# A change to a kernel

A Trainium2 kernel in raw Bass. Each change is traced through the code before it is run; then its result is given, and at the end why.

## The inputs

From the reference program:

~~~python
D_MODEL = 1024
BATCH = 1
SEQ = 256
DEPTH = 1
DEC_BATCH = 8
DEC_SEQ = 4
PAST_LEN = 2048
PAGE_SIZE = 128
SSM_WIDTH = D_MODEL // 2
SSM_GROUP = 16
SSM_GROUPS = SSM_WIDTH // SSM_GROUP
SSM_STATE = 64
DT_MIN = 0.001
DT_MAX = 0.1
ATT_WIDTH = D_MODEL // 2
ATT_HEADS = 4
V_DIM = ATT_WIDTH // ATT_HEADS
HEAD_DIM = V_DIM // 2
QK_DIM = 2 * HEAD_DIM
IN_COLS = SSM_WIDTH + 3 * ATT_WIDTH
ROPE_THETA = 10000.0
Q_BLOCK = 128
NEG_INF = -1e30
N_EXPERTS = 32
TOP_K = 4
D_EXPERT = D_MODEL
SWIGLU_LIMIT = 7.0
SWIGLU_ALPHA = 1.702
MOE_BLOCK = 128
NORM_EPS = 1e-6
kernel_name = 'hybrid_s5_diffattn_moe_step'
~~~

The reference program's inputs, by name, type and shape:

~~~text
x_prompt: float32 [1, 256, 1024]
x_sample: float32 [8, 4, 1024]
cache_k: float32 [1, 160, 128, 4, 128]
cache_v: float32 [1, 160, 128, 4, 128]
state_ssm_re: float32 [1, 8, 32, 64]
state_ssm_im: float32 [1, 8, 32, 64]
page_table: int32 [8, 16]
norm_mix_g: float32 [1, 1024]
w_in: float32 [1, 1024, 2048]
ssm_lambda_re: float32 [1, 32, 64]
ssm_lambda_im: float32 [1, 32, 64]
ssm_log_dt: float32 [1, 32]
ssm_b_re: float32 [1, 32, 64, 16]
ssm_b_im: float32 [1, 32, 64, 16]
ssm_c_re: float32 [1, 32, 16, 64]
ssm_c_im: float32 [1, 32, 16, 64]
ssm_d: float32 [1, 32, 16]
ssm_w_glu: float32 [1, 512, 512]
ssm_b_glu: float32 [1, 512]
lambda_q1: float32 [1, 64]
lambda_k1: float32 [1, 64]
lambda_q2: float32 [1, 64]
lambda_k2: float32 [1, 64]
attn_subln_g: float32 [1, 128]
w_branch_ssm: float32 [1, 512, 1024]
w_branch_attn: float32 [1, 512, 1024]
w_gate: float32 [1, 1024, 2048]
b_gate: float32 [1, 2048]
w_out: float32 [1, 1024, 1024]
norm_ffn_g: float32 [1, 1024]
w_router: float32 [1, 1024, 32]
b_router: float32 [1, 32]
w_gate_up: float32 [1, 32, 1024, 2048]
b_gate_up: float32 [1, 32, 2048]
w_down: float32 [1, 32, 1024, 1024]
b_down: float32 [1, 32, 1024]
norm_final_g: float32 [1024]
~~~

## The kernel

This version passes the check below. Parts that the changes do not touch are left out, as marked.

~~~python
import math
from contextlib import ExitStack
import numpy as np
import concourse.bass as bass
from concourse import mybir
ALU = mybir.AluOpType
ACT = mybir.ActivationFunctionType
AX = mybir.AxisListType
F32 = mybir.dt.float32
I32 = mybir.dt.int32
U32 = mybir.dt.uint32
ds = bass.ds
P = 128
D = 1024
KD = D // P
# ... lines 16 to 19 left out
T = SEQ + NSMP
TILES = [(0, 128), (128, 128), (256, 32)]
# ... lines 22 to 24 left out
H = 4
DV = 128
HD = 64
QC = 2 * NS
# ... lines 29 to 32 left out
NE = 32
TOPK = 4
CAP = 64
NOVER = 17
# ... lines 37 to 44 left out
NSLOT = 12
# ... lines 46 to 70 left out
    for t, (t0, n) in enumerate(TILES):
# ... lines 72 to 105 left out
NRAW, NSPLIT = 6, 3
RAW0 = NSLOT - NRAW
POOL_CHUNKS = (3, 6, 11)
def chunk_raw(i):
    return RAW0 + i % NRAW
def chunk_loaded(q, i):
    return (q * 2 + (i // NRAW - (i % NRAW < 4))) * 16 + (_loads[chunk_raw(i)] + 16)
# ... lines 113 to 123 left out
    at, out = 0, {}
# ... lines 125 to 130 left out
DVE_JOB = numbered([("hT", 5), ("vec", 1), ("qkv0", 6), ("prm", 1), ("x0", 1), ("qkv", 3), ("B", 8), ("C", 2), ("y", 4), ("fin", 1),
                    ("qk", 6), ("s", 8), ("oS", 1), ("oT", 3), ("bs", 8), ("ba", 8), ("out", 6), ("h2T", 5), ("lg", 3),
                    ("pos", 3), ("cnt", 1), ("end", 0)])
def build(nc, A):
    with ExitStack() as ctx:
        def sb(name, shape, dt=F32):
            return ctx.enter_context(nc.sbuf_tensor(name, shape, dt))
        def sem(name):
            return ctx.enter_context(nc.semaphore(name))
# ... lines 140 to 143 left out
        ring = sb("ring", [P, NSLOT, 2048])
        arena_at = base()
        arena = sb("arena", [P, 25568])
# ... lines 147 to 150 left out
        def C(name, n=P):
            o, w = CONST_COLS[name]
            return cst[0:n, o:o + w]
        ident, ones = C("ident"), C("ones")
        def at(off, *dims, n=P):
            size = math.prod(dims)
            v = arena[0:n, off:off + size]
            if len(dims) == 1:
                return v
            names = [f"d{i}" for i in range(len(dims))]
            return v.rearrange(f"p ({' '.join(names)}) -> p {' '.join(names)}", **dict(zip(names, dims)))
        hT = at(0, KD, T)
        qz = at(0, H, 2, T)
        h2T = at(0, KD, T)
# ... lines 165 to 211 left out
        ss = ring[0:32, 11, :]
        E = ring[0:32, 10, :]
# ... lines 214 to 239 left out
        slotk = at(R + 1098, 3, 4)
        gk = at(R + 1110, 3, 4)
        nmx = at(R + 1122, 3, 1)
        gsum = at(R + 1125, 3, 1)
        rowf = at(R + 1128, 3, 4)
# ... lines 245 to 251 stand in the diff
        as2 = rounded("act_split", arena_at + 4 * 1024, [P, KD, 2 * CAP])
        sel = rounded("selection", arena_at + 4 * 2048, [P, 3, CAP])
        bias_s = rounded("bias_split", arena_at + 4 * 5376, [64, 3 * D])
        bsg = rounded("bias_of_gate_up", arena_at + 4 * 13568, [64, P])
        bsd = rounded("bias_of_down", arena_at + 4 * 13696, [64, P])
        h2s = rounded("h2_split", arena_at + 4 * I0, [P, 2, 3, D])
        braw = at(8448, 3 * D, n=64)
        guL = at(8448, 2 * D, n=CAP)
# ... lines 260 to 265 stand in the diff
        yS = arena[CAP:P, 10496:10496 + D]
        zeros = yT.rearrange("p c t -> p (c t)")[0:64, 0:D]
        ycomb = ring[:, 0:6, :].rearrange("p s n -> p (s n)").rearrange("p (t k n) -> p t k n", t=3, k=4)
        junk = at(6912, D)
        eight = sb("eight", [P, 3, 8], U32)
        rowi = sb("rowi", [P, 3, 4], U32)
        jobi = sb("jobi", [P, 2 * NOVER + 1], I32)
        jobf = sb("jobf", [P, 2 * NOVER + 1])
# ... lines 274 to 285 left out
        loaded = [sem(f"loaded{s}") for s in range(NSLOT)]
# ... lines 287 to 289 left out
        s_late, s_xagain, s_bias, s_gfin = sem("late_params_in"), sem("x_again_in"), sem("biases_in"), sem("final_gain_in")
        s_kvout, s_out, s_yout = sem("kv_written"), sem("outputs_written"), sem("expert_rows_written")
        act_full, act_done = sem("act_bank_full"), sem("act_bank_emptied")
        dve_full, dve_done = sem("dve_bank_full"), sem("dve_bank_emptied")
        vs, as_, ps = sem("vector_step"), sem("scalar_step"), sem("pool_step")
        s_ssq, s_ssq2, s_gelu = sem("squares_summed"), sem("squares2_summed"), sem("gelu_done")
        s_rowf, s_hsum, s_hrms = sem("row_numbers"), sem("head_squares_summed"), sem("head_rms_ready")
# ... lines 297 to 311 left out
        s_eT, s_eh, s_el, s_pvd, s_oL, s_oS, s_oT, s_do = (
            sem("exps_turned"), sem("exps_high"), sem("exps_low"), sem("sample_pv"), sem("pv_low_copied"), sem("pv_summed"),
            sem("pv_turned"), sem("sample_out"))
        s_ln, s_sg, s_yglu, s_mg = sem("heads_normed"), sem("glu_gate"), sem("glu_done"), sem("merged")
        s_h2, s_xres, s_gexp, s_mask, s_route = (sem("h2_ready"), sem("residual_done"), sem("gate_exps"), sem("mask_ready"),
# ... lines 317 to 322 stand in the diff
                                                             sem("rows_selected"), sem("rows_copied"),
                                                             sem("x_high"), sem("x_split_ready"))
        e_guL, e_sum, e_g, e_u, e_sig, e_m, e_act, e_turn, e_ah, e_as = (
            sem("gate_up_low_copied"), sem("gate_up_summed"), sem("gate_clamped"), sem("up_clamped"), sem("sigmoid_done"),
            sem("gate_times_sigmoid"), sem("activation_ready"), sem("rows_turned"), sem("act_high"), sem("act_split_ready"))
        e_extra = sem("extra_job_done")
        e_yL, e_y, e_out = sem("down_low_copied"), sem("rows_summed"), sem("rows_written")
        c_hi, c_lov, c_lop, c_free = sem("chunk_high"), sem("chunk_low_by_vector"), sem("chunk_low_by_gpsimd"), sem("chunk_used")
        block = ctx.enter_context(nc.Block())
        def slot(name):
            return ring[:, SLOT[name], :]
        def wait_loaded(eng, name, i=0):
            eng.wait_ge(loaded[SLOT[name]], loaded_at(name, i))
# ... lines 336 to 340 left out
        turned_x, turned_a = turned[:, :, 0:CAP], turned[:, :, CAP:]
        def wait_low(eng, q, i):
            pool, n = chunk_low(q, i)
            eng.wait_ge(c_lop if pool else c_lov, n)
        def extra_jobs(eng):
            eng.wait_ge(s_route, 1)
            return eng.value_load(jobi[0:1, 2 * NOVER:2 * NOVER + 1], min_val=0, max_val=NOVER)
# ... lines 348 to 350 left out
        def _(sp):
            def load(name, src, dst=None):
                if free_at(name):
                    sp.wait_ge(freed[SLOT[name]], free_at(name))
                sp.dma_start(slot(name) if dst is None else dst, src).then_inc(loaded[SLOT[name]], 16)
            for t, (t0, n) in enumerate(TILES):
                sp.dma_start(x[0:n, t, :], xin[t]).then_inc(s_x, 16)
            sp.dma_start(pages[:, :], A["page_table"].rearrange("a b -> (a b)").unsqueeze(0)).then_inc(s_pages, 16)
# ... lines 359 to 363 left out
            def pages_of(kind, cache, b):
                for s in range(4):
                    name = f"{kind}{s}"
                    sp.wait_ge(freed[SLOT[name]], free_at(name, b))
                    for j in range(4):
                        page = sp.value_load(pages[0:1, ds(b * NPG + (4 * s + j), 1)], min_val=0, max_val=159)
                        sp.dma_start(ring[:, SLOT[name], j * 512:(j + 1) * 512],
                                     cache[ds(page, 1), :, :].rearrange("o p n -> p (o n)")).then_inc(loaded[SLOT[name]], 16)
# ... lines 372 to 391 left out
            def chunk(q, i, e):
# ... lines 393 to 395 left out
                if i < 8:
                    sp.dma_start(ring[:, s, :], wgu[ds(e, 1), i, :, :].rearrange("o p n -> p (o n)")).then_inc(loaded[s], 16)
                else:
                    sp.dma_start(ring[:, s, :].rearrange("p (k n) -> p k n", k=2),
                                 wdn[ds(e, 1), i - 8, :, :, :].rearrange("o p k n -> p (o k) n")).then_inc(loaded[s], 16)
            def first_chunk(c):
# ... lines 402 to 406 left out
                sp.dma_start(ring[:, s, :], wgu[0, c, :, :]).then_inc(loaded[s], 16)
# ... lines 408 to 414 left out
            for i in range(4):
                s = chunk_raw(i)
                wait_low(sp, NE - 1, i + NRAW)
                sp.dma_start(ring[:, s, :].rearrange("p (k n) -> p k n", k=2), wdn[NE - 1, i, :, :, :]).then_inc(loaded[s], 16)
            extra = extra_jobs(sp)
            with sp.Fori(0, NOVER) as o:
                with sp.If(extra > o):
                    e = sp.value_load(jobi[0:1, ds(o, 1)], min_val=0, max_val=NE - 1)
                    for c in range(12):
# ... lines 424 to 426 left out
                        if c < 8:
                            sp.dma_start(ring[:, s, :], wgu[ds(e, 1), c, :, :].rearrange("o p n -> p (o n)")).then_inc(loaded[s], 16)
                        else:
                            sp.dma_start(ring[:, s, :].rearrange("p (k n) -> p k n", k=2),
                                         wdn[ds(e, 1), c - 8, :, :, :].rearrange("o p k n -> p (o k) n")).then_inc(loaded[s], 16)
                with sp.Else():
                    sp.wait_ge(s_route, 1)
        @block.scalar
        def _(act):
            n_step = [0]
            def step(ins):
                n_step[0] += 1
                ins.then_inc(as_, 1)
                act.wait_ge(as_, n_step[0])
# ... lines 441 to 465 left out
            def rms(t, n, dump, done):
                step(nc.scalar.activation(dump[0:n, :], x[0:n, t, :], ACT.Square, accum_out=sc[0:n, t:t + 1]))
                nc.scalar.activation(sc[0:n, t:t + 1], sc[0:n, t:t + 1], ACT.Sqrt, scale=1.0 / D, bias=epsc[0:n, :]).then_inc(done, 1)
# ... lines 469 to 493 left out
            for i in range(4):
                nc.scalar.activation(uT[:, i, :], job(ACT_JOB["u"] + i)[:, 0:T], ACT.Copy).then_inc(act_done, 1)
            act.wait_ge(s_prm, 1)
            def inputs(ct):
                if ct:
                    act.wait_ge(s_zfree, ct)
                for jj in range(4):
                    for c, z in enumerate((zr, zi)):
                        pz = job(ACT_JOB[f"z{ct}"] + 2 * jj + c)
                        nc.scalar.activation(z[:, jj, 0:SEQ], pz[:, 0:SEQ], ACT.Copy)
                        nc.scalar.activation(z[:, jj, SEQ:W5].rearrange("p (b s) -> p b s", s=NS + 1)[:, :, 1:],
                                             pz[:, SEQ:T].rearrange("p (b s) -> p b s", s=NS), ACT.Copy).then_inc(act_done, 1)
# ... lines 506 to 533 left out
            def p_exp(n):
# ... lines 535 to 540 left out
                nc.scalar.activation(sc[:, 14:15], C("ones")[:, 0:1], ACT.Copy).then_inc(s_pexp, 1)
            p_exp(0)
            for n in range(8):
# ... lines 544 to 546 left out
                nc.scalar.activation(pWT[:, n % 2, 0:w // 128, :],
                                     job(ACT_JOB["wT"] + n)[:, 0:w].rearrange("p (k q) -> p k q", q=P),
                                     ACT.Copy).then_inc(act_done, 1)
            def key_high(i, pg):
# ... lines 551 to 554 left out
                nc.scalar.activation(keyh[:, g % 2, :, (pg % 2) * P:(pg % 2 + 1) * P],
                                     psum[:, pg % 2, :].rearrange("p (h c) -> p h c", h=H), ACT.Copy).then_inc(p_keyh, 1)
            def scores_low(i, b):
                act.wait_ge(s_group, i * (NPG // 2) + (2 * b + 2))
                nc.scalar.activation(ss[:, b * 512:(b + 1) * 512], psum[32:64, 2 + b, :], ACT.Copy).then_inc(s_low, 1)
            def new_low(i):
                act.wait_ge(s_new, i + 1)
                nc.scalar.activation(snw[:, :], psum[32:64, 6, 0:NSMP], ACT.Copy).then_inc(s_low, 1)
# ... lines 563 to 566 left out
            def exps_high(j):
                act.wait_ge(s_eT, j + 1)
                nc.scalar.activation(e2[0:NSMP, NPG, 0:32], psum[0:NSMP, 7, 0:32], ACT.Copy)
                nc.scalar.activation(e2[:, 0:NPG, 0:32], psum[:, 6, :].rearrange("p (g c) -> p g c", g=NPG),
                                     ACT.Copy).then_inc(s_eh, 1)
            def value_high(j, pg):
                if pg % 4 == 0:
                    act.wait_ge(loaded[SLOT[f"V{pg // 4}"]], loaded_at(f"V{pg // 4}", j))
                if pg >= 3:
                    act.wait_ge(p_used, j * NPG + (pg - 2))
                nc.scalar.activation(valh[:, pg % 3, :], ring[:, SLOT[f"V{pg // 4}"], (pg % 4) * 512:(pg % 4 + 1) * 512],
                                     ACT.Copy).then_inc(p_valh, 1)
            def out_low(j):
                act.wait_ge(s_pvd, j + 1)
                nc.scalar.activation(oL, psum[32:64, 7, :], ACT.Copy).then_inc(s_oL, 1)
# ... lines 582 to 607 left out
            act.wait_ge(dve_done, DVE_JOB["s"])
# ... lines 609 to 620 left out
            for t, (t0, n) in enumerate(TILES):
                act.dma_start(x[0:n, t, :], xin[t]).then_inc(s_xagain, 16)
            for i in range(4):
                nc.scalar.activation(sg[:, i, :], job(ACT_JOB["glu"] + i)[:, 0:T], ACT.Sigmoid,
                                     bias=vecT[:, 24 + i:25 + i]).then_inc(act_done, 1)
            for t, (t0, n) in enumerate(TILES):
                act.wait_ge(s_xres, t + 1)
                rms(t, n, junk, s_ssq2)
# ... lines 629 to 634 stand in the diff
            act.wait_ge(s_h2s, 3)
# ... lines 636 to 651 stand in the diff
            def sigm(j):
                act.wait_ge(e_g, j + 1)
                nc.scalar.activation(sig, gg, ACT.Sigmoid, scale=ALPHA).then_inc(e_sig, 1)
            def copy_x(j, shift=0):
                act.wait_ge(e_gath, j + (1 + shift))
                nc.scalar.activation(xa[0:CAP, :].rearrange("p (b n) -> p b n", b=2), psum[0:CAP, 6:8, :], ACT.Copy).then_inc(e_xg, 1)
            def high_x(turn):
                act.wait_ge(e_turn, turn)
                nc.scalar.activation(xs_[:, :, 0:CAP], turned_x, ACT.Copy).then_inc(e_xh, 1)
            def high_a(turn):
                act.wait_ge(e_turn, turn)
                nc.scalar.activation(as2[:, :, 0:CAP], turned_a, ACT.Copy).then_inc(e_ah, 1)
# ... lines 664 to 673 stand in the diff
            copy_x(1)
            for c in range(NSPLIT + 1, 8):
                high(0, 4 + c)
            copy_gu(0, 11)
            high_x(2)
            high(1, 0)
            sigm(0)
            high(1, 1)
            with act.Fori(1, NE) as j:
                high(j, 2)
                high(j, 3)
                copy_x(j + 1)
                for i in (4, 5, 6):
                    high(j, i)
                high_a(j + 2)
                for i in (7, 8, 9, 10):
                    high(j, i)
# ... lines 691 to 693 left out
                high(j, 11)
                sigm(j)
                high(j + 1, 0)
                high(j + 1, 1)
# ... lines 698 to 700 left out
            for i in (2, 3):
                high(NE, i)
            copy_y(NE, 3)
            extra = extra_jobs(act)
            with act.Fori(0, NOVER) as o:
# ... lines 706 to 718 left out
                with act.Else():
                    act.wait_ge(s_route, 1)
# ... lines 721 to 730 left out
        def _(pool):
# ... lines 732 to 735 left out
            pool.dma_start(ydram[NE * CAP:, :].rearrange("(p a) n -> p a n", p=64),
                           zeros.unsqueeze(1).to_broadcast([64, NOVER, D])).then_inc(s_zero, 16)
            pool.wait_ge(s_zero, 16)
            with pool.Fori(0, NB) as j:
                for pg in range(0, NPG, 2):
                    pool.wait_ge(p_valh, j * NPG + (pg + 1))
                    nc.gpsimd.tensor_tensor(vall[:, pg % 3, :], ring[:, SLOT[f"V{pg // 4}"], (pg % 4) * 512:(pg % 4 + 1) * 512],
                                            valh[:, pg % 3, :], ALU.subtract).then_inc(p_vall, 1)
            def low(q, i):
                pool.wait_ge(c_hi, q * 12 + (i - 3))
                nc.gpsimd.tensor_tensor(wlo[:, i % NSPLIT, :], ring[:, chunk_raw(i), :], whi[:, i % NSPLIT, :],
                                        ALU.subtract).then_inc(c_lop, 1)
            def rows_out(j):
                pool.wait_ge(e_y, j + 1)
                pool.dma_start(ydram[ds(j * CAP, CAP), :], yS).then_inc(e_out, 16)
# ... lines 751 to 762 left out
            with pool.Fori(0, NOVER) as o:
                with pool.If(extra > o):
# ... lines 765 to 769 left out
                    pool.sem_inc(e_extra, 1)
                with pool.Else():
                    pool.sem_inc(e_extra, 1)
            pool.wait_ge(e_out, 16 * NE)
            pool.wait_ge(e_extra, NOVER)
            for t, (t0, n) in enumerate(TILES):
                for k in range(TOPK):
                    pool.indirect_dma_start(ycomb[0:n, t, k, :], None, ydram,
                                            bass.IndirectOffsetOnAxis(rowi[0:n, t, k:k + 1], 0),
                                            bounds_check=NJOB * CAP - 1).then_inc(s_gath[t], 16)
        @block.tensor
        def _(pe):
# ... lines 782 to 788 left out
            def dbank():
                i = nd[0]
                nd[0] += 1
                if i >= 3:
                    pe.wait_ge(dve_done, i - 2)
# ... lines 794 to 809 left out
            pe.wait_ge(dve_done, DVE_JOB["qkv0"])
# ... lines 811 to 840 left out
            pe.sem_inc(freed[SLOT["w_in7"]], 1)
# ... lines 842 to 854 left out
            pe.wait_ge(dve_done, DVE_JOB["C"])
# ... lines 856 to 885 left out
            pe.sem_inc(freed[SLOT["w_gate7"]], 1)
            pe.wait_ge(dve_done, DVE_JOB["fin"])
# ... lines 888 to 906 left out
            pe.wait_ge(dve_done, DVE_JOB["s"])
# ... lines 908 to 924 left out
            def keys_turn(i, pg):
                if pg % 4 == 0:
                    pe.wait_ge(loaded[SLOT[f"K{pg // 4}"]], loaded_at(f"K{pg // 4}", i))
# ... lines 928 to 996 left out
            pe.wait_ge(dve_done, DVE_JOB["oS"])
# ... lines 998 to 1027 left out
            for name, src, ready in (("w_bs", yT, 1), ("w_ba", oT, None)):
# ... lines 1029 to 1032 left out
                else:
                    pe.wait_ge(dve_done, DVE_JOB["bs"])
# ... lines 1035 to 1040 left out
            pe.wait_ge(s_mg, 1)
            pe.sem_inc(freed[SLOT["w_glu"]], 1)
            for name in ("w_bs0", "w_bs1", "w_ba0", "w_ba1"):
                pe.sem_inc(freed[SLOT[name]], 1)
# ... lines 1045 to 1054 left out
            pe.wait_ge(dve_done, DVE_JOB["h2T"])
            for i in range(4):
                pe.sem_inc(freed[SLOT[f"w_out{i}"]], 1)
# ... lines 1058 to 1066 left out
            pe.wait_ge(dve_done, DVE_JOB["lg"])
# ... lines 1068 to 1072 left out
            for t, (t0, n) in enumerate(TILES):
# ... lines 1074 to 1077 left out
                mm(b[0:n, 0:NE], C("tri", n)[:, 0:n], mask[0:n, t, :], t == 0, True).then_inc(dve_full, 1)
# ... lines 1079 to 1095 left out
            def products(q, i, out, stat, steps, end=False):
                wait_low(pe, q, i)
                for r in range(steps):
                    for p, w in enumerate((whi, wlo)):
                        for b in range(4 // steps):
                            last = mm(psum[:, out + b, :], stat[:, r, :],
                                      w[:, i % NSPLIT, (r * (4 // steps) + b) * 512:(r * (4 // steps) + b + 1) * 512],
                                      False, end and r == steps - 1 and p == 1)
                last.then_inc(c_free, 1)
            def gate_up(j, chunks, shift=0, ahead=True):
                pe.wait_ge(e_xs, j + (1 + shift))
                pe.wait_ge(e_bg, j + (1 + shift))
                if not isinstance(j, int):
                    pe.wait_ge(e_sum, j)
                for b in range(4):
                    mm(psum[:, b, :], bsg[:, :], bias_s[:, b * 512:(b + 1) * 512], True, False)
                for k, (q, i) in enumerate(chunks):
                    if ahead and k == 2:
                        select(j + 1)
                    if ahead and k == 5:
                        if not isinstance(j, int):
# ... lines 1117 to 1119 left out
            def down(j, chunks):
                pe.wait_ge(e_as, j + 1)
                pe.wait_ge(e_bd, j + 1)
                pe.wait_ge(e_y, j)
                for b in range(2):
                    mm(psum[:, 4 + b, :], bsd[:, :], bias_s[:, (4 + b) * 512:(5 + b) * 512], True, False)
                for k, (q, i) in enumerate(chunks):
# ... lines 1127 to 1135 stand in the diff
                down(j - 1, [(j, i) for i in range(8, 12)])
            pe.wait_ge(e_act, NE)
            turn(NE)
            down(NE - 1, [(NE, i) for i in range(4)])
            extra = extra_jobs(pe)
            with pe.Fori(0, NOVER) as o:
# ... lines 1142 to 1150 left out
                with pe.Else():
                    pe.wait_ge(s_route, 1)
        @block.vector
        def _(v):
            n_step, n_bank = [0], [0]
            def step(ins):
                n_step[0] += 1
                ins.then_inc(vs, 1)
                v.wait_ge(vs, n_step[0])
            def job(stage, i):
                assert DVE_JOB[stage] + i == n_bank[0], (stage, i, n_bank[0])
# ... lines 1162 to 1165 left out
            TT, TS, STT, CP = nc.vector.tensor_tensor, nc.vector.tensor_scalar, nc.vector.scalar_tensor_tensor, nc.vector.tensor_copy
            def bc(ap, axis, shape):
                return ap.unsqueeze(axis).to_broadcast(shape)
# ... lines 1169 to 1171 left out
            for t, (t0, n) in enumerate(TILES):
                v.wait_ge(s_ssq, t + 1)
                inverse(sc[0:n, 3 + t:4 + t], sc[0:n, t:t + 1])
                TS(x[0:n, t, :], x[0:n, t, :], sc[0:n, 3 + t:4 + t], None, ALU.mult).then_inc(s_xn, 1)
            at_h = 0
            for t, (t0, n) in enumerate(TILES):
                for half in range(2 if n == 128 else 1):
                    b = job("hT", at_h)
                    kk = 4 if n == 128 else 8
                    CP(hT[:, 4 * half:4 * half + kk, t0:t0 + n], b[:, 0:kk * n].rearrange("p (k q) -> p k q", k=kk)
                       ).then_inc(dve_done, 1)
                    at_h += 1
            b = job("vec", 0)
            v.wait_ge(dve_done, 5)
            step(CP(vecT[:, :], b[:, 0:32]))
            TT(hT[:, :, :], hT[:, :, :], bc(vecT[:, 0:8], 2, [P, KD, T]), ALU.mult).then_inc(dve_done, 1)
            qt = at(I0 + 4096, 4, 256)
            def rotate(t):
                n = TILES[t][1]
                cs, sn_ = (C(q, n)[:, t * 32:(t + 1) * 32].unsqueeze(1).to_broadcast([n, 8, 32]) for q in ("ropec", "ropes"))
                for c in range(3):
                    b = job("qkv", c) if t == 2 else job("qkv0", 3 * t + c)
                    if c == 2:
                        CP(vt[0:n, t, :], b[0:n, :]).then_inc(dve_done, 1)
# ... lines 1196 to 1205 left out
                    v.sem_inc(dve_done, 1)
# ... lines 1207 to 1213 left out
            TT(prm[:, 1, :], pw[:, 2, :], pw[:, 3, :], ALU.subtract).then_inc(s_fr, 1)
# ... lines 1215 to 1217 left out
            nc.vector.tensor_reduce(sc[:, 6:8], lamv[:, 0:3:2, :], AX.X, ALU.add).then_inc(s_lamd, 1)
# ... lines 1219 to 1243 left out
            v.sem_inc(dve_done, 1)
            b = job("x0", 0)
            CP(x0T[:, :, :, :].rearrange("p c b j -> p c (b j)"), b[:, 0:256].rearrange("p (c r) -> p c r", c=2)).then_inc(dve_done, 1)
# ... lines 1247 to 1259 left out
            v.sem_inc(s_Bpad, 1)
            rotate(2)
            v.wait_ge(vs, n_step[0])
            v.sem_inc(s_kvtok, 1)
            for i in range(8):
                b = job("B", i)
                CP(bbT[:, i // 4, 4 * (i % 4):4 * (i % 4) + 4, :], b.rearrange("p (j q) -> p j q", j=4)).then_inc(dve_done, 1)
            for c in range(2):
# ... lines 1268 to 1274 left out
                ins.then_inc(dve_done, 1)
# ... lines 1276 to 1278 left out
            for ct in range(NCT):
# ... lines 1280 to 1284 left out
                TT(cosT, t2, t4, ALU.subtract).then_inc(s_angT, 1)
# ... lines 1286 to 1292 left out
                if ct:
                    v.wait_ge(dve_full, DVE_JOB["y"] + ct)
# ... lines 1295 to 1308 left out
                v.sem_inc(s_zfree, 1)
                TT(t1, t1, t2, ALU.subtract)
                step(TT(t3, t3, t4, ALU.add))
                v.sem_inc(s_xT5, 1)
# ... lines 1313 to 1324 left out
                v.sem_inc(dve_done, 1)
            v.sem_inc(s_s5, 1)
# ... lines 1327 to 1329 left out
            v.sem_inc(s_fin, 1)
            v.sem_inc(dve_done, 1)
            v.wait_ge(act_full, ACT_JOB["wT"])
            step(nc.vector.memset(qz, 0.0))
            for t, (t0, n) in enumerate(TILES):
                b = job("qk", 2 * t)[:, 0:H * n].rearrange("p (h q) -> p h q", h=H)
                CP(qz[0:64, :, 0, t0:t0 + n], b[0:64])
                CP(qz[64:128, :, 1, t0:t0 + n], b[64:128]).then_inc(dve_done, 1)
                b = job("qk", 2 * t + 1)[:, 0:H * n].rearrange("p (h q) -> p h q", h=H)
                CP(kT[:, :, t0:t0 + n], b).then_inc(dve_done, 1)
            def p_first(n):
# ... lines 1341 to 1344 left out
                v.sem_inc(dve_done, 1)
                step(nc.vector.tensor_reduce(st4[:, n % 2, 0:2], pS[:, n % 2, :, 0:w], AX.X, ALU.max))
                step(TS(st4[:, n % 2, 0:2], st4[:, n % 2, 0:2], -SCALE, None, ALU.mult))
                v.sem_inc(s_nb, 1)
            def p_second(n):
# ... lines 1350 to 1357 left out
                STT(pW[:, n % 2, 0:w], pE[:, n % 2, 1, 0:w], r[:, 1:2], pW[:, n % 2, 0:w], ALU.mult, ALU.add).then_inc(s_w, 1)
            p_first(0)
            for n in range(8):
# ... lines 1361 to 1363 left out
                if n in (4, 7):
                    i = n // 5
                    v.wait_ge(s_pv, 4 * (i + 1))
                    CP(ot[:, i, :], psum[:, 7, :]).then_inc(s_pvr, 1)
            v.wait_ge(s_late, 64)
            step(TS(subg, subg, 1.0 - LAM_INIT, None, ALU.mult))
            def head_norm(t, n):
# ... lines 1371 to 1373 left out
                nc.vector.tensor_reduce(st4[0:n, 0, :], sq, AX.X, ALU.add).then_inc(s_hsum, 1)
# ... lines 1375 to 1377 left out
                TT(o, o, subg[0:n, :].unsqueeze(1).to_broadcast([n, H, DV]), ALU.mult).then_inc(s_ln, 1)
# ... lines 1379 to 1387 left out
            def q_block(i, own):
# ... lines 1389 to 1391 left out
                high, low = (qs[:, o:o + 72 * H].rearrange("p (h c) -> p h c", h=H)[:, :, 0:QC].rearrange(
                    "p h (c s) -> p h c s", c=2) for o in (0, 32))
                own(CP(high, q))
                TT(low, q, high, ALU.subtract).then_inc(s_qb, 1)
            def key_low(i, pg):
                v.wait_ge(p_keyh, i * NPG + (pg + 1))
                place = (slice(None), (pg // 2) % 2, slice(None), slice((pg % 2) * P, (pg % 2 + 1) * P))
                TT(keyl[place], psum[:, pg % 2, :].rearrange("p (h c) -> p h c", h=H), keyh[place], ALU.subtract).then_inc(p_keyl, 1)
            def value_low(j, pg):
                v.wait_ge(p_valh, j * NPG + (pg + 1))
                TT(vall[:, pg % 3, :], ring[:, SLOT[f"V{pg // 4}"], (pg % 4) * 512:(pg % 4 + 1) * 512], valh[:, pg % 3, :],
                   ALU.subtract).then_inc(p_vallv, 1)
# ... lines 1404 to 1409 left out
            def new_sum(i, own):
# ... lines 1411 to 1416 left out
                TS(nbias, mcol, -SCALE, None, ALU.mult).then_inc(s_nbias, 1)
# ... lines 1418 to 1421 left out
            def exps_low(j):
                v.wait_ge(s_eh, j + 1)
                TT(e2[0:NSMP, NPG, 32:64], psum[0:NSMP, 7, 0:32], e2[0:NSMP, NPG, 0:32], ALU.subtract)
                TT(e2[:, 0:NPG, 32:64], psum[:, 6, :].rearrange("p (g c) -> p g c", g=NPG), e2[:, 0:NPG, 0:32],
                   ALU.subtract).then_inc(s_el, 1)
            def out_sum(j, own):
# ... lines 1428 to 1430 left out
                TS(oS, oS, rden, None, ALU.mult).then_inc(s_oS, 1)
            def out_heads(j, own):
                v.wait_ge(s_oT, j + 1)
                own(CP(on.rearrange("p h c s -> p h (c s)"), psum[:, 7, 0:40 * H].rearrange("p (h c) -> p h c", h=H)[:, :, 0:QC]))
                STT(oTs[:, :, ds(j * NS, NS)], on[:, :, 1, :], sc[:, 11:12], on[:, :, 0, :], ALU.mult, ALU.add).then_inc(s_do, 1)
# ... lines 1436 to 1459 left out
            step(TS(qs[:, :], cst[:, 0:72 * H + 32], 0.0, None, ALU.mult))
            step(CP(knh[:, :, :], kT[:, :, SEQ:T]))
            step(CP(vnh[:, :], vt[0:NSMP, 2, :]))
            step(TT(knl[:, :, :], kT[:, :, SEQ:T], knh[:, :, :], ALU.subtract))
            step(TT(vnl[:, :], vt[0:NSMP, 2, :], vnh[:, :], ALU.subtract))
            v.sem_inc(s_newkv, 1)
# ... lines 1466 to 1476 left out
            step(CP(ot[0:NSMP, 2, :], job("oS", 0)[0:NSMP, :]))
            v.sem_inc(dve_done, 1)
            head_norm(2, NSMP)
            for t, (t0, n) in enumerate(TILES):
                CP(oT[:, :, t0:t0 + n], job("oT", t)[:, 0:H * n].rearrange("p (h q) -> p h q", h=H)).then_inc(dve_done, 1)
            v.wait_ge(act_done, ACT_JOB["glu"] + 4)
            TT(yT, yT, sg, ALU.mult).then_inc(s_yglu, 1)
            for i in range(KD):
                TT(mg[:, i, :], gates[:, i, :], job("bs", i)[:, 0:T], ALU.mult).then_inc(dve_done, 1)
            for i in range(KD):
                step(TT(tmp, gates[:, KD + i, :], job("ba", i)[:, 0:T], ALU.mult))
                v.sem_inc(dve_done, 1)
                step(TT(mg[:, i, :], mg[:, i, :], tmp, ALU.add))
            v.sem_inc(s_mg, 1)
            v.wait_ge(s_xagain, 48)
            for t, (t0, n) in enumerate(TILES):
                for half in range(2):
                    xx = x[0:n, t, half * 512:(half + 1) * 512]
# ... lines 1495 to 1500 stand in the diff
                step(STT(h2[0:n, t, :], x[0:n, t, :], sc[0:n, 3:4], gvec[0:n, :], ALU.mult, ALU.mult))
                v.sem_inc(s_h2, 1)
            for t, (t0, n) in enumerate(TILES):
                v.wait_ge(s_h2h, t + 1)
                TT(h2s[0:n, 1, t, :], h2[0:n, t, :], h2s[0:n, 0, t, :], ALU.subtract).then_inc(s_h2s, 1)
            at_h = 0
            for t, (t0, n) in enumerate(TILES):
                for half in range(2 if n == 128 else 1):
                    kk = 4 if n == 128 else 8
# ... lines 1510 to 1515 stand in the diff
                step(nc.vector.max(mx8[0:n, t, :], lg[0:n, t, :]))
                step(nc.vector.max_index(eight[0:n, t, :], mx8[0:n, t, :], lg[0:n, t, :]))
                TS(nmx[0:n, t, :], mx8[0:n, t, 0:1], -1.0, None, ALU.mult).then_inc(s_nmx, 1)
                step(CP(idxf[0:n, t, :], eight[0:n, t, 0:TOPK]))
                step(TT(oneh[0:n, t], C("iota", n)[:, 0:NE].unsqueeze(1).to_broadcast([n, TOPK, NE]),
                        bc(idxf[0:n, t, :], 2, [n, TOPK, NE]), ALU.is_equal))
                step(nc.vector.tensor_reduce(mask[0:n, t, :], oneh[0:n, t].rearrange("p k e -> p e k"), AX.X, ALU.add))
                v.sem_inc(s_mask, 1)
            for t, (t0, n) in enumerate(TILES):
                v.wait_ge(s_gexp, t + 1)
                step(nc.vector.reciprocal(gsum[0:n, t, :], gsum[0:n, t, :]))
                TS(gk[0:n, t, :], gk[0:n, t, :], gsum[0:n, t, :], None, ALU.mult)
            for t, (t0, n) in enumerate(TILES):
                b = job("pos", t)[0:n, 0:NE]
                step(STT(posm[0:n, t, 0:NE], b, 1.0, mask[0:n, t, :], ALU.add, ALU.mult))
                TS(posm[0:n, t, 0:NE], posm[0:n, t, 0:NE], -1.0, None, ALU.add)
                nc.vector.memset(posm[0:n, t, NE:NE + 2], -1.0)
                step(TT(tk[0:n, t], oneh[0:n, t], b.unsqueeze(1).to_broadcast([n, TOPK, NE]), ALU.mult))
                v.sem_inc(dve_done, 1)
# ... lines 1535 to 1556 stand in the diff
                step(STT(basek[0:n, t, :], basek[0:n, t, :], float(NE - 1), idxf[0:n, t, :], ALU.add, ALU.subtract))
                step(TT(basek[0:n, t, :], basek[0:n, t, :], big[0:n, t, :], ALU.mult))
# ... lines 1559 to 1569 stand in the diff
                for s, (t0, n) in enumerate(TILES):
                    if t is None:
                        ins = TS(sel[0:n, s, :], C("iota", n), posm[0:n, s, ds(e, 1)], None, ALU.is_equal)
                    else:
                        ins = TS(sel[0:n, s, :], C("iota", n), C("tile0", n)[:, ds(t, 1)], posm[0:n, s, ds(e, 1)],
                                 ALU.add, ALU.is_equal)
# ... lines 1576 to 1586 stand in the diff
                   ALU.add).then_inc(e_sum, 1)
                v.wait_ge(e_sum, j + 1)
                TS(gg, gus[:, 0::2], LIMIT, None, ALU.min).then_inc(e_g, 1)
                TS(uu, gus[:, 1::2], LIMIT, -LIMIT, ALU.min, ALU.max).then_inc(e_u, 1)
            def activate(j):
# ... lines 1592 to 1595 left out
                STT(xa[CAP:P, :], uu, 1.0, gg, ALU.add, ALU.mult).then_inc(e_act, 1)
            def low_x(j, shift=0):
                v.wait_ge(e_xh, j + (1 + shift))
                TT(xs_[:, :, CAP:], turned_x, xs_[:, :, 0:CAP], ALU.subtract).then_inc(e_xs, 1)
            def low_a(j):
                v.wait_ge(e_ah, j + 1)
                TT(as2[:, :, CAP:], turned_a, as2[:, :, 0:CAP], ALU.subtract).then_inc(e_as, 1)
            def sum_y(j):
                v.wait_ge(e_yL, j + 1)
                v.wait_ge(e_out, j * 16)
                TT(yS.rearrange("p (b n) -> p b n", b=2), psum[0:CAP, 4:6, :], yL.rearrange("p (b n) -> p b n", b=2),
# ... lines 1607 to 1629 stand in the diff
                select(j + 2, j + 2)
                low(j, 6)
                low_a(j - 1)
                for i in (7, 8, 9, 10):
                    low(j, i)
# ... lines 1635 to 1637 left out
                low(j, 11)
                activate(j)
                low(j + 1, 0)
                low(j + 1, 1)
# ... lines 1642 to 1644 left out
            for i in (2, 3):
                low(NE, i)
            sum_y(NE - 1)
            most = extra_jobs(v)
            with v.Fori(0, NOVER) as o:
                with v.If(most > o):
                    j = v.snap(o + NE)
                    e = v.value_load(jobi[0:1, ds(o, 1)], min_val=0, max_val=NE - 1)
                    t = v.value_load(jobi[0:1, ds(o + NOVER, 1)], min_val=0, max_val=4)
# ... lines 1654 to 1657 left out
                    for c in range(12):
# ... lines 1659 to 1662 left out
                        low(o + (NE + (c + 4) // 12), (c + 4) % 12)
                    sum_y(j)
                with v.Else():
                    v.wait_ge(s_route, 1)
            for t, (t0, n) in enumerate(TILES):
# ... lines 1668 to 1670 left out
                v.sem_inc(s_comb, 1)
            v.wait_ge(s_gfin, 16)
            for t, (t0, n) in enumerate(TILES):
# ... lines 1674 to 1676 left out
                v.sem_inc(s_ynorm, 1)
# ... lines 1678 to 1698 left out
~~~

## The check

Each version is built for the chip and then run in the instruction-level simulator with its race detector on. The run must end, and the outputs must be finite and agree with the reference within bounds. A version can fail by a data race, a semaphore race, a deadlock, NaN or inf, wrong values, a read of memory that it has not written, or a refusal by the build. The simulator fills memory that was never written with NaN and refuses most reads of bytes that still belong to an earlier tile.

## Change 1, to the kernel above

~~~diff
--- before.py
+++ after.py
@@ -245,7 +245,6 @@
         big = at(R + 1140, 3, 4)
         basek = at(R + 1152, 3, 4)
         cnt = at(R + 1164, 6, NE)
-        ytab = at(5376, NOVER, NE)
         whi = rounded("w_high", ring_at, [P, NSPLIT, 2048])
         wlo = rounded("w_low", ring_at + NSPLIT * 8192, [P, NSPLIT, 2048])
         xs_ = rounded("x_split", arena_at, [P, KD, 2 * CAP])
@@ -260,6 +259,7 @@
         sig = at(8448, D, n=CAP)
         xa = at(8448 + D, D)
         gus = at(10496, 2 * D, n=CAP)
+        ytab = at(10496, NOVER, NE)
         yL = at(10496, D, n=CAP)
         gg = at(12544, D, n=CAP)
         uu = at(K0 + 2176, D, n=CAP)
@@ -317,6 +317,7 @@
                                                  sem("routing_ready"))
         s_nmx = sem("router_max")
         s_comb, s_gath = sem("combined"), [sem(f"rows_gathered{t}") for t in range(3)]
+        s_bhigh = sem("bias_high_done")
         s_zero, s_h2h, s_h2s, s_bsplit = (sem("rows_zeroed"), sem("h2_high"), sem("h2_split_done"), sem("bias_split_done"))
         s_tab = sem("job_table_step")
         e_sel, e_bg, e_bd, e_gath, e_xg, e_xh, e_xs = (sem("selection_ready"), sem("gate_bias_row_ready"), sem("down_bias_row_ready"),
@@ -629,6 +630,15 @@
             for t, (t0, n) in enumerate(TILES):
                 act.wait_ge(s_h2, t + 1)
                 nc.scalar.activation(h2s[0:n, 0, t, :], h2[0:n, t, :], ACT.Copy).then_inc(s_h2h, 1)
+            def high(q, i):
+                act.wait_ge(loaded[chunk_raw(i)], chunk_loaded(q, i))
+                if not (isinstance(q, int) and q * 12 + i < 4 + NSPLIT):
+                    act.wait_ge(c_free, q * 12 + (i - 3 - NSPLIT))
+                nc.scalar.activation(whi[:, i % NSPLIT, :], ring[:, chunk_raw(i), :], ACT.Copy).then_inc(c_hi, 1)
+            act.wait_ge(s_mg, 1)
+            act.wait_ge(dve_done, DVE_JOB["h2T"])
+            for c in range(NSPLIT):
+                high(0, 4 + c)
             act.wait_ge(s_h2, 3)
             act.dma_start(gvec, A["norm_final_g"].partition_broadcast(P)).then_inc(s_gfin, 16)
             act.wait_ge(dve_done, DVE_JOB["lg"])
@@ -636,16 +646,13 @@
             for half in range(2):
                 act.dma_start(braw[32 * half:32 * half + 32, 0:2 * D], A["b_gate_up"][0]).then_inc(s_bias, 16)
                 act.dma_start(braw[32 * half:32 * half + 32, 2 * D:3 * D], A["b_down"][0]).then_inc(s_bias, 16)
+            act.wait_ge(s_bias, 64)
+            nc.scalar.activation(bias_s[:, :], braw, ACT.Copy).then_inc(s_bhigh, 1)
             for t, (t0, n) in enumerate(TILES):
                 act.wait_ge(s_nmx, t + 1)
                 step(nc.scalar.activation(gk[0:n, t, :], mx8[0:n, t, 0:TOPK], ACT.Exp, bias=nmx[0:n, t, :],
                                           accum_out=gsum[0:n, t, :]))
                 nc.scalar.activation(sc[:, 14:15], C("ones")[:, 0:1], ACT.Copy).then_inc(s_gexp, 1)
-            def high(q, i):
-                act.wait_ge(loaded[chunk_raw(i)], chunk_loaded(q, i))
-                if not (isinstance(q, int) and q * 12 + i < 4 + NSPLIT):
-                    act.wait_ge(c_free, q * 12 + (i - 3 - NSPLIT))
-                nc.scalar.activation(whi[:, i % NSPLIT, :], ring[:, chunk_raw(i), :], ACT.Copy).then_inc(c_hi, 1)
             def copy_gu(q, i):
                 act.wait_ge(c_free, chunk_used(q, i))
                 nc.scalar.activation(guL.rearrange("p (b n) -> p b n", b=4), psum[CAP:P, 0:4, :], ACT.Copy).then_inc(e_guL, 1)
@@ -664,10 +671,6 @@
             def copy_y(q, i):
                 act.wait_ge(c_free, chunk_used(q, i))
                 nc.scalar.activation(yL.rearrange("p (b n) -> p b n", b=2), psum[CAP:P, 4:6, :], ACT.Copy).then_inc(e_yL, 1)
-            act.wait_ge(s_mg, 1)
-            act.wait_ge(dve_done, DVE_JOB["h2T"])
-            for c in range(NSPLIT):
-                high(0, 4 + c)
             copy_x(0)
             high_x(1)
             high(0, 4 + NSPLIT)
@@ -1127,9 +1130,9 @@
                     products(q, i, 4, as2[:, 2 * k:2 * k + 2, :], 2, k == 3)
             pe.wait_ge(act_done, ACT_JOB["end"])
             pe.wait_ge(dve_done, DVE_JOB["end"])
-            pe.wait_ge(s_bsplit, 1)
             select(0)
             turn(0)
+            pe.wait_ge(s_bsplit, 1)
             gate_up(0, [(0, 4 + c) for c in range(8)])
             with pe.Fori(1, NE) as j:
                 gate_up(j, [(j, i) for i in range(8)])
@@ -1495,6 +1498,11 @@
                     step(TT(xx, xx, job("out", 2 * t + half)[0:n, :], ALU.add))
                     v.sem_inc(dve_done, 1)
                 v.sem_inc(s_xres, 1)
+            def low(q, i):
+                if i in POOL_CHUNKS:
+                    return
+                v.wait_ge(c_hi, q * 12 + (i - 3))
+                TT(wlo[:, i % NSPLIT, :], ring[:, chunk_raw(i), :], whi[:, i % NSPLIT, :], ALU.subtract).then_inc(c_lov, 1)
             for t, (t0, n) in enumerate(TILES):
                 v.wait_ge(s_ssq2, t + 1)
                 inverse(sc[0:n, 3:4], sc[0:n, t:t + 1])
@@ -1510,6 +1518,8 @@
                     CP(h2T[:, 4 * half:4 * half + kk, t0:t0 + n],
                        job("h2T", at_h)[:, 0:kk * n].rearrange("p (k q) -> p k q", k=kk)).then_inc(dve_done, 1)
                     at_h += 1
+            for c in range(NSPLIT):
+                low(0, 4 + c)
             for t, (t0, n) in enumerate(TILES):
                 step(TT(lg[0:n, t, :], job("lg", t)[0:n, 0:NE], brt[0:n, :], ALU.add))
                 v.sem_inc(dve_done, 1)
@@ -1535,22 +1545,24 @@
                 step(nc.vector.tensor_reduce(slotk[0:n, t, :], tk[0:n, t], AX.X, ALU.add))
             step(CP(cnt[:, 0, :], job("cnt", 0)[:, 0:NE]))
             v.sem_inc(dve_done, 1)
-            step(TS(cnt[:, 1, :], cnt[:, 0, :], float(CAP), None, ALU.is_gt))
-            for m in range(2, 5):
-                step(STT(cnt[:, 1, :], cnt[:, 0, :], float(m * CAP), cnt[:, 1, :], ALU.is_gt, ALU.add))
-            step(nc.vector.tensor_tensor_scan(cnt[:, 2, :], C("ones")[:, 0:NE], cnt[:, 1, :], 0.0, ALU.mult, ALU.add))
-            step(TT(cnt[:, 3, :], cnt[:, 2, :], cnt[:, 1, :], ALU.subtract))
-            jobs, full = C("jobs"), [P, NOVER, NE]
-            step(TT(ytab, bc(jobs, 2, full), cnt[:, 2, :].unsqueeze(1).to_broadcast(full), ALU.is_ge))
-            step(nc.vector.tensor_reduce(jobf[:, 0:NOVER], ytab, AX.X, ALU.add))
-            step(TT(ytab, ytab, cnt[:, 1, :].unsqueeze(1).to_broadcast(full), ALU.mult))
-            step(nc.vector.tensor_reduce(jobf[:, NOVER:2 * NOVER], ytab, AX.X, ALU.add))
-            step(TT(jobf[:, NOVER:2 * NOVER], jobs, jobf[:, NOVER:2 * NOVER], ALU.subtract))
-            step(TS(jobf[:, NOVER:2 * NOVER], jobf[:, NOVER:2 * NOVER], 1.0, 4.0, ALU.add, ALU.min))
-            step(TS(jobf[:, 0:NOVER], jobf[:, 0:NOVER], NE - 1.0, None, ALU.min))
-            step(CP(jobf[:, 2 * NOVER:2 * NOVER + 1], cnt[:, 2, NE - 1:NE]))
-            step(CP(jobi[:, :], jobf[:, :]))
-            for t, (t0, n) in enumerate(TILES):
+            def job_table():
+                step(TS(cnt[:, 1, :], cnt[:, 0, :], float(CAP), None, ALU.is_gt))
+                for m in range(2, 5):
+                    step(STT(cnt[:, 1, :], cnt[:, 0, :], float(m * CAP), cnt[:, 1, :], ALU.is_gt, ALU.add))
+                step(nc.vector.tensor_tensor_scan(cnt[:, 2, :], C("ones")[:, 0:NE], cnt[:, 1, :], 0.0, ALU.mult, ALU.add))
+                step(TT(cnt[:, 3, :], cnt[:, 2, :], cnt[:, 1, :], ALU.subtract))
+                jobs, full = C("jobs"), [P, NOVER, NE]
+                step(TT(ytab, bc(jobs, 2, full), cnt[:, 2, :].unsqueeze(1).to_broadcast(full), ALU.is_ge))
+                step(nc.vector.tensor_reduce(jobf[:, 0:NOVER], ytab, AX.X, ALU.add))
+                step(TT(ytab, ytab, cnt[:, 1, :].unsqueeze(1).to_broadcast(full), ALU.mult))
+                step(nc.vector.tensor_reduce(jobf[:, NOVER:2 * NOVER], ytab, AX.X, ALU.add))
+                step(TT(jobf[:, NOVER:2 * NOVER], jobs, jobf[:, NOVER:2 * NOVER], ALU.subtract))
+                step(TS(jobf[:, NOVER:2 * NOVER], jobf[:, NOVER:2 * NOVER], 1.0, 4.0, ALU.add, ALU.min))
+                step(TS(jobf[:, 0:NOVER], jobf[:, 0:NOVER], NE - 1.0, None, ALU.min))
+                step(CP(jobf[:, 2 * NOVER:2 * NOVER + 1], cnt[:, 2, NE - 1:NE]))
+                step(CP(jobi[:, :], jobf[:, :]))
+            def row_numbers(t):
+                n = TILES[t][1]
                 step(TT(tk[0:n, t], oneh[0:n, t], cnt[0:n, 3, :].unsqueeze(1).to_broadcast([n, TOPK, NE]), ALU.mult))
                 step(nc.vector.tensor_reduce(basek[0:n, t, :], tk[0:n, t], AX.X, ALU.add))
                 step(TS(big[0:n, t, :], slotk[0:n, t, :], float(CAP), None, ALU.is_ge))
@@ -1559,11 +1571,6 @@
                 step(TT(basek[0:n, t, :], basek[0:n, t, :], idxf[0:n, t, :], ALU.add))
                 step(STT(rowf[0:n, t, :], basek[0:n, t, :], float(CAP), slotk[0:n, t, :], ALU.mult, ALU.add))
                 step(CP(rowi[0:n, t, :], rowf[0:n, t, :]))
-            v.wait_ge(s_bias, 64)
-            step(CP(bias_s[:, :], braw))
-            step(TT(bias_s[32:64, :], braw[32:64, :], bias_s[32:64, :], ALU.subtract))
-            v.sem_inc(s_bsplit, 1)
-            v.sem_inc(s_route, 1)
             def select(j, e, t=None, shift=0):
                 if not (isinstance(j, int) and j == 0):
                     v.wait_ge(e_gath, j + shift)
@@ -1576,11 +1583,6 @@
                 ins.then_inc(e_sel, 1)
             def bias_row(out, e, done):
                 TS(out[:, :], C("upper", 64), C("expert", 64)[:, ds(e, 1)], None, ALU.mult).then_inc(done, 1)
-            def low(q, i):
-                if i in POOL_CHUNKS:
-                    return
-                v.wait_ge(c_hi, q * 12 + (i - 3))
-                TT(wlo[:, i % NSPLIT, :], ring[:, chunk_raw(i), :], whi[:, i % NSPLIT, :], ALU.subtract).then_inc(c_lov, 1)
             def clamp(j):
                 v.wait_ge(e_guL, j + 1)
                 TT(gus.rearrange("p (b n) -> p b n", b=4), psum[0:CAP, 0:4, :], guL.rearrange("p (b n) -> p b n", b=4),
@@ -1607,23 +1609,29 @@
                    ALU.add).then_inc(e_y, 1)
             step(nc.vector.memset(xa[CAP:P, :], 0.0))
             select(0, 0)
+            v.wait_ge(s_bhigh, 1)
+            TT(bias_s[32:64, :], braw[32:64, :], bias_s[32:64, :], ALU.subtract).then_inc(s_bsplit, 1)
             bias_row(bsg, 0, e_bg)
             bias_row(bsd, 0, e_bd)
-            for c in range(NSPLIT):
-                low(0, 4 + c)
             low_x(0)
             select(1, 1)
-            for c in range(NSPLIT, 6):
+            low(0, 4 + NSPLIT)
+            job_table()
+            for c in range(NSPLIT + 1, 6):
                 low(0, 4 + c)
             select(2, 2)
-            for c in range(6, 8):
-                low(0, 4 + c)
+            row_numbers(0)
+            low(0, 10)
+            row_numbers(1)
+            low(0, 11)
             clamp(0)
             bias_row(bsg, 1, e_bg)
             low_x(1)
             low(1, 0)
             activate(0)
             low(1, 1)
+            row_numbers(2)
+            v.sem_inc(s_route, 1)
             with v.Fori(1, NE) as j:
                 for i in (2, 3, 4, 5):
                     low(j, i)
~~~

### Trace

1. The hunks, in order.
- `ytab` moves from arena words 5376..5920 to 10496..11040, on 128 partitions.
- New semaphore `s_bhigh`.
- Scalar: `high` is defined earlier. `high(0,4..6)` and its waits on `s_mg` and `DVE_JOB["h2T"]` move ahead of the `gvec` DMA. Touches `whi`, ring slots, `loaded`, `c_hi`.
- Scalar: new wait `s_bias` 64, and a Copy of `braw` into `bias_s` that raises `s_bhigh`.
- Scalar: the old `high` definition and the old calls are removed.
- Tensor: the `s_bsplit` wait moves below `select(0)` and `turn(0)`.
- Vector: `low` is defined earlier; `low(0,4..6)` moves before the "lg" loop. Touches `wlo`, `c_lov`.
- Vector: `job_table` and `row_numbers` become functions. The `s_bias` wait, the bias copy and the `s_route` increment leave this place.
- Vector: the bias subtraction follows `select(0, 0)`. `job_table`, `row_numbers(0..2)` and `s_route` are spread through expert 0.

2. Can the early `high`/`low` calls deadlock? `chunk_raw(4..6)` gives slots 10, 11, 6. For q=0, `q*12+i` is 4, 5, 6, all below 7, so there is no `c_free` wait.
`DVE_JOB["h2T"]` is the count before that stage: "out" has six jobs and `h2T` comes next. It is met by the "out" loop, which precedes `s_xres` and so `s_h2`, which Scalar has already waited for.
`low(0,4)` and `low(0,5)` wait `c_hi` 1 and 2; i=6 is in `POOL_CHUNKS` and returns. Scalar raises `c_hi` before its `dve_done >= DVE_JOB["lg"]` wait, so Vector is not waiting on a Scalar that waits on it.
The waits inside `first_chunk` are left out. The printed lines show no cycle.

3. Early writes to `whi` (slots 0..2) and `wlo` (slots 3..5). `whi` keeps both of its guards. `wlo` is written after `c_hi`, which comes behind the same guards. TensorE itself frees the `w_out` slots at `dve_done >= DVE_JOB["h2T"]`, so that count marks its last ring weights as consumed. The slot table is left out; the guards move along with the calls.

4. Scalar's copy into `bias_s`, words 5376..8448 on partitions 0..63. It reads `braw` (8448..11520) after `s_bias` 64, which is four DMAs of 16 each, the full count.
It overlaps `junk` (6912..7936), written by Scalar's `rms`. Those writes complete through `step` waits on the same engine.
The old `ytab` lay at 5376 and would have met the new earlier write; its move removes that overlap. Other tenants of 5376..8448 are left out. The copy stands behind `dve_done >= DVE_JOB["lg"]` and `s_h2s` 3. ScalarE already writes the `rounded` tensors `h2s` and `whi` with Copy; an SBUF source and destination are legal for it.

5. The bias subtraction. `v.wait_ge(s_bhigh, 1)` orders it after the copy, and so after the DMAs. Both inputs start at partition 32. `pe.wait_ge(s_bsplit, 1)` stays ahead of `gate_up`, the first reader of `bias_s`. The bodies of TensorE's `select` and `turn` are left out. This read is ordered.

6. Does `xa` overwrite `braw`? `xa = at(8448 + D, D)` is words 9472..10496 on 128 partitions. `braw` is 8448..11520 on partitions 0..63, so they overlap there.
Vector's `memset(xa[CAP:P, :])` touches partitions 64..127, outside `braw`.
Scalar's `copy_x(0)` writes `xa[0:CAP, :]`: partitions 0..63, words 9472..10496. The subtraction reads `braw[32:64, :]`, all 3072 words, so the two share partitions 32..63, words 9472..10496.
Before the change: the subtraction was a `step`, then Vector's `select(0, 0)` raised `e_sel`. TensorE also waited `s_bsplit` before `select(0)`, which leads to `e_gath`, and `copy_x` waits `act.wait_ge(e_gath, j + (1 + shift))` = 1. The read was ordered before the write twice over.

7. The same chain after the change. Vector issues `select(0, 0)`, whose last instruction raises `e_sel`; only then come the `s_bhigh` wait and the subtraction. TensorE runs `select(0)` after `act_done`/`dve_done` "end", with the `s_bsplit` wait now below `turn(0)`.
`dve_done` "end" is reached at the increment after `CP(cnt[:, 0, :], ...)`, before the subtraction. `act_done` "end" is a Scalar count, raised before the subtraction, and says nothing of it.
Scalar's path from the `bias_s` copy to `copy_x(0)` waits only `s_nmx` (1..3, raised in the "lg" loop), its own `as_` steps, and `e_gath` 1. None follows the subtraction.
Could TensorE's hidden `select` wait on it? For j=0 Vector's counters raised after the subtraction are `s_bsplit`, `e_bg`, `e_bd`, `e_xs`, and the printed waits on them sit in `gate_up` and `down`. The hunk moves `s_bsplit` past `select(0)` explicitly.
So Scalar's write of `xa[0:64]` and Vector's read of `braw[32:64]` have no semaphore between them. The Trainium skill, "Trainium Architecture — The Big Picture", states that the engines run independently and synchronise only through semaphores. This is a write-after-read race, and it is present on every schedule as a missing edge, even if the subtraction happens to finish first.

8. The new `ytab`, words 10496..11040. Among the printed placements it overlaps `braw`, `gus`, `yL` and `yS`.
- `braw`: the last read is the subtraction. `job_table` follows `low_x(0)` and `low(0,7)`. `low(0,7)` waits `c_hi` 4; `high(0,7)` waits `c_free >= 7-3-3 = 1`, raised in `gate_up(0)` after `s_bsplit`. That chain closes it.
- `gus`: written in `clamp(0)` on Vector after the stepped table work.
- `yL`, `yS`: first written after `down(0)`, which waits `e_as`, later still.
`guL` (8448..10496) ends just below `ytab`; its write waits `c_free` for the last chunk, behind `s_bsplit`.

9. The delayed routing. `row_numbers` reads `cnt[0:n, 3, :]`, written in `job_table`, which is issued first and stepped. `s_route` rises after `row_numbers(2)`, whose last `step` has completed `rowi`. `extra_jobs` waits `s_route` before reading `jobi`, and the gathers follow. All `step` calls remain outside `Fori`, so `vs` counts stay static. The order of `c_lov` increments is still chunks 4, 5, 7, 8, 9, 10, with 6 and 11 on GpSimd. The placement of `tk`, `oneh` and `cnt` (base `R`) is left out.

10. Weighing. The deadlock questions close in step 2, and the `ytab` move closes in step 8. The one fault the printed lines show is step 7: `copy_x(0)` overwrites words 9472..10496 of partitions 32..63 with nothing ordering it after the moved read of `braw[32:64, :]`. Wrong biases could follow, but the race detector should report the unordered pair first. The forecast is a data race.

Verdict before the run: it fails with a data race (chance of passing: 10 in 100).

### Result

The version failed with a data race.

~~~text
RaceCondition: Single-core race (core 0)
WRITE(arena) without proper synchronization with prior op READ(arena) which is DVE instruction #793, but this WRITE is only synchronized with DVE instructions through #792.
Prior Instruction I-5771 : DVE TensorTensor wait:S[bias_high_done]>=1 out=[dt.float32r@bias_split_61_set+98304:[[3072, 32], [1, 3072]]] in=[dt.float32@arena_set+826624:[[25568, 32], [1, 3072]], dt.float32r@bias_split_61_set+98304:[[3072, 32], [1, 3072]]] op=AluOpType.subtract  update:S[bias_split_done]++1
Current Instruction I-2125 : ACT Activation wait:S[rows_selected]>=1 out=[dt.float32@arena_set+9472:[[25568, 64], [1, 1024]]] in=[dt.float32@psum_set+3072:[[4096, 64], [1, 1024]], 0, 1, 0] func=ActivationFunctionType.Copy  update:S[rows_copied]++1
~~~

## Trying a fix

Step 7 found this fault. The READ is DVE #793, I-5771, the subtraction of `braw[32:64, :]` raising `s_bsplit`; the WRITE is ACT I-2125, `copy_x(0)` at arena word 9472, waiting only `rows_selected` 1, ordered through DVE #792. A wait on `s_bsplit` before `copy_x(0)` supplies the edge.

~~~diff
--- before.py
+++ after.py
@@ -672,4 +672,5 @@
                 act.wait_ge(c_free, chunk_used(q, i))
                 nc.scalar.activation(yL.rearrange("p (b n) -> p b n", b=2), psum[CAP:P, 4:6, :], ACT.Copy).then_inc(e_yL, 1)
+            act.wait_ge(s_bsplit, 1)
             copy_x(0)
             high_x(1)
~~~

`s_bsplit` rises when the subtraction completes, so the write of `xa[0:CAP, :]` now follows the read. Vector's subtraction needs only `s_bhigh`, which Scalar raised earlier, so no cycle arises; no count changes. Later writes to `guL`, `sig` and `ytab` already stand behind TensorE's wait on `s_bsplit`. The remaining risk is that left-out placements of `tk`, `oneh` or `idxf` meet a tenant written before the delayed `row_numbers(2)`. A pass is likely. Chance of passing: 84 in 100.

The patched version passed the check.

The passing run confirms that `act.wait_ge(s_bsplit, 1)` supplies the edge; the patched version was not run on a chip. It cures the fault and keeps every hunk, giving up the overlap of `copy_x(0)` with the subtraction. In the forecast, "needs only `s_bhigh`" is too narrow: Vector's earlier waits, such as `s_gexp`, come first, and Scalar raises that before `copy_x(0)` as well. The forecast's risk over `tk`, `oneh` and `idxf` guessed at left-out placements.

## Why change 1 failed

The rule comes from the Trainium skill, "Trainium Architecture — The Big Picture": engines run in parallel and synchronise only through semaphores. A write that reuses another engine's source bytes therefore has to be ordered after that read by a semaphore, or by a chain of them, that starts from the read's completion. Before the change the `step` ahead of Vector's `select(0, 0)` and TensorE's `s_bsplit` wait ahead of its own `select(0)` both gave it.

A chip is exposed too: if the Copy lands first, 1024 columns of the low half of `bias_s` are computed from token rows; how often the timing allows that is not run.

The trace in hindsight. Steps 6 and 7 decided it, and the missing edge that they name is the one reported. One sentence of step 7 is false as a list: the counters that Vector raises after the subtraction also include `c_lov`, from `low(0,7)` on, and `e_sel`, from `select(1, 1)` on. The printed TensorE code reaches those later counts only from `gate_up` on, so the conclusion stands.

Step 7 asked whether TensorE's left-out `select` waits on anything after the subtraction and answered from printed waits alone; the message settles it. Steps 2, 3, 4, 5 and 9 rested partly on left-out lines (`first_chunk`, the slot table, other tenants of 5376..8448, TensorE's `select` and `turn`, base `R`). The patched version adds one wait and keeps all those moves, so they raise no deadlock or race in the simulator with that wait in place. The trace named no second fault, and the run showed none.

To carry over. When a change moves the last read of an aliased staging region (here `braw` under `xa`) later in one engine's stream, list every other name on those words and partitions, and check that each one's first write after that read is still ordered behind it, directly or through a chain of semaphores. Check as well any wait that the same change moves down on a third engine, since it may have carried the ordering.
